# A change to a kernel

A Trainium2 kernel in raw Bass for eight cores. Each change is traced through the code before it is run; then its result is given, and at the end why.

## The inputs

From the reference program:

~~~python
D_MODEL = 1024
BATCH = 1
SEQ = 2048
DEPTH = 1
DN_HEADS = 4
DN_HEAD_DIM = 128
DN_WIDTH = DN_HEADS * DN_HEAD_DIM
CONV_WIDTH = 4
CHUNK = 64
DA_HEADS = 4
DA_QK_DIM = 64
DA_V_DIM = 2 * DA_QK_DIM
DA_WIDTH = DA_HEADS * DA_V_DIM
DA_QK_WIDTH = DA_HEADS * 2 * DA_QK_DIM
LAYER_INDEX = 0
LAMBDA_INIT = 0.8 - 0.6 * math.exp(-0.3 * LAYER_INDEX)
Q_BLOCK = 128
EPS = 1e-6
NEG_INF = -1e30
IN_SPLITS = (3 * DN_WIDTH, DN_WIDTH, DN_HEADS, DN_HEADS,
             DA_QK_WIDTH, DA_QK_WIDTH, DA_WIDTH, DA_WIDTH,
             D_MODEL, D_MODEL)
N_IN = sum(IN_SPLITS)
IN_SPLIT_IDX = [int(i) for i in np.cumsum(IN_SPLITS)[:-1]]
kernel_name = "hybrid_gdn_diffattn_gated_merge"
_drawn_inputs = setup_inputs
def setup_inputs(seed: int = 0) -> dict:
    key = jax.random.key(seed)
    ks = jax.random.split(key, 20)
    nrm = lambda k, shape, s: jax.random.normal(k, shape, jnp.float32) * s
    dt = jnp.exp(jax.random.uniform(ks[5], (DN_HEADS,), jnp.float32,
                                    math.log(1e-3), math.log(1e-1)))
    return {
        "x": nrm(ks[0], (BATCH, SEQ, D_MODEL), 1.0),
        "norm_w": 1.0 + nrm(ks[1], (D_MODEL,), 0.02),
        "w_in": nrm(ks[2], (D_MODEL, N_IN), D_MODEL ** -0.5),
        "conv_w": nrm(ks[3], (CONV_WIDTH, 3 * DN_WIDTH), CONV_WIDTH ** -0.5),
        "a_log": jnp.log(jax.random.uniform(ks[4], (DN_HEADS,), jnp.float32, 1.0, 16.0)),
        "dt_bias": dt + jnp.log(-jnp.expm1(-dt)),
        "dn_norm_w": 1.0 + nrm(ks[6], (DN_HEAD_DIM,), 0.02),
        "q_norm_w": 1.0 + nrm(ks[7], (DA_QK_DIM,), 0.02),
        "k_norm_w": 1.0 + nrm(ks[8], (DA_QK_DIM,), 0.02),
        "lambda_q1": nrm(ks[9], (DA_QK_DIM,), 0.1),
        "lambda_k1": nrm(ks[10], (DA_QK_DIM,), 0.1),
        "lambda_q2": nrm(ks[11], (DA_QK_DIM,), 0.1),
        "lambda_k2": nrm(ks[12], (DA_QK_DIM,), 0.1),
        "da_norm_w": 1.0 + nrm(ks[13], (DA_V_DIM,), 0.02),
        "w_out_a": nrm(ks[14], (DN_WIDTH, D_MODEL), DN_WIDTH ** -0.5),
        "w_out_b": nrm(ks[15], (DA_WIDTH, D_MODEL), DA_WIDTH ** -0.5),
        "w_out": nrm(ks[16], (D_MODEL, D_MODEL), D_MODEL ** -0.5),
    }
def setup_inputs(seed=0):
    import zlib
    import numpy as np
    out = dict(_drawn_inputs(seed))
    spreads = {}
    factors = {'norm_w': 3.575,
     'dn_norm_w': 27.694,
     'q_norm_w': 8.0,
     'k_norm_w': 8.0,
     'lambda_q1': 28.768,
     'lambda_k1': 43.231,
     'lambda_k2': 34.456,
     'da_norm_w': 35.109,
     'lambda_q2': 8.0}
    for name, (base, spread) in spreads.items():
        noise = np.random.default_rng([zlib.crc32(name.encode()), seed]).standard_normal(out[name].shape)
        drawn = base * np.exp(spread * noise) if base else spread * noise
        out[name] = __import__('jax').numpy.asarray(drawn.astype(out[name].dtype))
    for name, factor in factors.items():
        out[name] = (out[name] * factor).astype(out[name].dtype)
    return out
~~~

## The kernel

This version passes the check below. Parts that the changes do not touch are left out, as marked.

~~~python
from contextlib import ExitStack
import numpy as np
import concourse.bass as bass
from concourse import mybir
F32 = mybir.dt.float32
F32R = mybir.dt.float32r
BF16 = mybir.dt.bfloat16
ALU = mybir.AluOpType
ACT = mybir.ActivationFunctionType
AX_X = mybir.AxisListType.X
P = 128
CORES = 8
D_MODEL = 1024
SEQ = 2048
OWN = SEQ // CORES
HEADS = 4
HEAD = 128
QK = 64
WIDTH = HEADS * HEAD
KT = D_MODEL // P
TT = SEQ // P
OT = OWN // P
NB = 512
# ... lines 24 to 27 left out
CHAN_RAW = 3
CHAN_FIRST = (WIDTH, WIDTH + P)
COL_AB = 4 * WIDTH
COL_Q = COL_AB + 2 * HEADS
COL_K = COL_Q + WIDTH
COL_V = COL_K + WIDTH
# ... lines 34 to 39 left out
def split3(nc, out, w_hi, w_lo, x_hi, x_lo, first, last):
    nc.tensor.matmul(out, w_hi, x_hi, start=first, stop=False)
    nc.tensor.matmul(out, w_hi, x_lo, start=False, stop=False)
    return nc.tensor.matmul(out, w_lo, x_hi, start=False, stop=last)
class Constants:
    MADE = ("ident", "tri_incl", "ident_b")
    def __init__(self, nc, k, ins, ctx):
        self.nc, self.k, self.ins = nc, k, ins
        sem = lambda n: ctx.enter_context(nc.semaphore("const_" + n))
        self.s_norm, self.s_cols, self.s_query = sem("norm_loaded"), sem("columns_loaded"), sem("query_column_scaled")
        self.s_fill, self.s_made = sem("filled"), sem("made")
# ... lines 51 to 74 left out
class Stored:
    def __init__(self, nc, ctx):
        sem = lambda n: ctx.enter_context(nc.semaphore("stored_" + n))
        self.norm, self.v, self.convs = ([sem(f"{n}{i}") for i in range(2)] for n in ("keys_queries", "values", "convs"))
        self.rows = [sem(f"rows{i}") for i in range(4)]
        self.norm_end, self.v_end = [(TT + OT) // 2 * 32] * 2, [TT // 2 * 16] * 2
# ... lines 81 to 83 left out
class Decay:
    V = ("bias", "neg", "abs", "max0", "one_plus", "g_pos", "g", "b_plus", "beta")
    A = ("exp_a", "exp_abs", "exp_b", "ln", "eg", "erest", "elast")
    def __init__(self, nc, k, ins, ctx, ps):
        self.nc, self.k, self.ins, self.ps = nc, k, ins, ps
        sem = lambda n: ctx.enter_context(nc.semaphore("dc_" + n))
        sb = lambda n, s: ctx.enter_context(nc.sbuf_tensor("dc_" + n, s, F32))
        self.a_log, self.dt_b = sb("a_log", [P, HEADS]), sb("dt_bias", [P, HEADS])
        self.y, self.ab, self.e, self.eb, self.half = (sb(n, [P, HEADS, TT]) for n in ("y", "abs", "e", "eb", "half"))
        self.ones, self.gt = sb("ones", [P, P]), k.gt
        self.s_ld, self.s_v, self.s_a, self.s_mm, self.s_m = (sem(n) for n in ("loaded", "vector_done", "scalar_done", "summed", "masks"))
# ... lines 95 to 159 left out
def phase_attn_proj(nc, k, ins, h_hi, h_lo, w_in, q_s, k_s, v_s):
# ... lines 161 to 163 left out
    PIECE = 2
    PIECES = KT // PIECE
    RING = 4
    LOGITS = 2 * HEADS
    VW = LOGITS + WIDTH
    VH = VW // 2
    DECAY_TILE = TT + 2
    V_, K_, Q_ = range(3)
# ... lines 172 to 175 left out
    with ExitStack() as ctx:
        const = Constants(nc, k, ins, ctx)
        sem = lambda n: ctx.enter_context(nc.semaphore("ap_" + n))
        sb = lambda n, s, d=F32: ctx.enter_context(nc.sbuf_tensor("ap_" + n, s, d))
        w_raw = k.w_stage[:, 0:KT * VW].rearrange("p (j c n) -> p j c n", j=PIECES, c=PIECE)
        w_hi, w_lo = sb("w_hi", [P, KT, VW], F32R), sb("w_lo", [P, KT, VW], F32R)
# ... lines 182 to 189 left out
        ps = ctx.enter_context(nc.psum_tensor("ap_ps", [P, RING, NB], F32))
# ... lines 191 to 193 left out
        s_whi, s_wlo = sem("w_hi_ready"), sem("w_lo_ready")
# ... lines 195 to 206 left out
        cols = {K_: COL_K, V_: COL_V, Q_: COL_Q}
# ... lines 208 to 216 left out
        def _(sp):
            def load_w(cat):
                for j in range(PIECES):
                    rows = slice(j * PIECE, (j + 1) * PIECE)
                    if cat:
                        sp.wait_ge(s_wlo, (cat - 1) * PIECES + j + 1)
                    at = LOGITS if cat == V_ else 0
# ... lines 224 to 344 left out
        def _(dve):
# ... lines 346 to 363 left out
            def x_lo(t):
                for b in range(TB):
                    dve.wait_ge(s_xhi, t * TB + b + 1)
                    for i in range(CB):
                        c = b * CB + i
                        h = h_hi[:, c, t * P:(t + 1) * P].bitcast(F32)
                        last = nc.vector.scalar_tensor_tensor(h_lo[:, c, t * P:(t + 1) * P], psT[:, b, i * P:(i + 1) * P],
# ... lines 371 to 415 left out
        def _(pe):
# ... lines 417 to 435 left out
            for n, (cat, t) in enumerate(tiles):
                rows = slice(t * P, (t + 1) * P)
# ... lines 438 to 468 left out
def phase_chan_proj(nc, k, h_hi, h_lo, w_in, a_s, qa_s, z_s, g_s):
# ... lines 470 to 472 left out
    RAW, RING, ROWS = CHAN_RAW, 2, 4
    LAG = 2
# ... lines 475 to 484 left out
    turns = []
# ... lines 486 to 499 left out
    for u, turn in enumerate(turns):
        turn.at = u
# ... lines 502 to 507 left out
    with ExitStack() as ctx:
        sem = lambda n: ctx.enter_context(nc.semaphore("cp_" + n))
        sb = lambda n, s, d=F32: ctx.enter_context(nc.sbuf_tensor("cp_" + n, s, d))
# ... lines 511 to 520 left out
        ps = ctx.enter_context(nc.psum_tensor("cp_ps", [P, BANKS * NB], F32))
# ... lines 522 to 524 left out
        s_whi, s_wlo, s_mm = sem("w_hi_ready"), sem("w_lo_ready"), sem("projected")
# ... lines 526 to 533 left out
        def bank(turn, back=0, start=0):
            at = turn.lead - back + start
# ... lines 536 to 541 left out
        def _(sp):
# ... lines 543 to 551 left out
            for u in range(len(turns) + LAG + 1):
# ... lines 553 to 555 left out
                done = turns[u - LAG - 1] if LAG + 1 <= u else None
# ... lines 557 to 739 left out
class Steps:
    def __init__(self, names):
        self.names = names
        self.per_pass = len(names)
    def after(self, passes, name):
        return passes * self.per_pass + self.names.index(name) + 1
def phase_delta(nc, k, ins, a_s, qa_s, z_s, q_s, k_s, v_s):
    Q = NB // P
    PASSES, LAST = TG, TG - 1
    GROUPS = 2
    PER = PASSES // GROUPS
    OWN0 = Q - OT
    STREAMS = range(HEADS)
    PK = HEADS * Q
    GK = PER * PK
    BLK = 32
    HALF = P // 2
    STEPS = BLK - 2
# ... lines 758 to 764 left out
    at = lambda t, i: t // Q % PER * PK + i * Q + t % Q
    own = lambda t: t >= TT - OT
    with ExitStack() as ctx:
        sem = lambda n: ctx.enter_context(nc.semaphore("dl_" + n))
        sb = lambda n, s, d=F32: ctx.enter_context(nc.sbuf_tensor("dl_" + n, s, d))
# ... lines 770 to 772 left out
        K, KT_ = sb("K", [P, PASSES, HEADS, Q, P]), sb("KT", [P, PASSES, HEADS, Q, P])
        V = sb("V", [P, PER, HEADS, Q, P])
        early = k.early_loads
# ... lines 776 to 801 left out
        s_rows, s_in, s_sub, s_fwd, s_out = sem("rows_gathered"), sem("blocks_in"), sem("blocks_started"), sem("substituted"), sem("blocks_out")
# ... lines 803 to 806 left out
        s_ks, s_r, s_pv, s_vn, s_ps, s_S = sem("keys_state"), sem("residual"), sem("new_values"), sem("new_values_copied"), sem("state_product"), sem("state_added")
# ... lines 808 to 811 left out
        rows = lambda ap, n=Q: ap[:, None, :].to_broadcast([P, n, P])
        cols = lambda ap, n=Q: ap[:, :, None].to_broadcast([P, n, P])
# ... lines 814 to 857 left out
        def _(pool):
# ... lines 859 to 862 left out
            def decay_own_keys():
                for i in STREAMS:
                    pool.wait_ge(s_tk, upto(LAST, i))
                    keys = K[:, LAST, i, OWN0:Q]
# ... lines 867 to 967 left out
        def _(dve):
# ... lines 969 to 980 left out
            def blocks_in(g):
                dve.wait_ge(s_rows, (g + 1) * PER * (P // BLK))
                nc.vector.transpose(A[:, :, :], rows_in[:, :, :].rearrange("p k i -> p i k")).then_inc(s_in, 1)
                dve.wait_ge(s_in, g + 1)
                nc.vector.tensor_scalar(T[:, :, :], A[:, :, :], -1.0, None, ALU.mult).then_inc(s_sub, 1)
# ... lines 986 to 988 left out
            def substitute(g, j):
# ... lines 990 to 993 left out
                nc.vector.tensor_tensor(part, A[:, j + 1:BLK, j:j + 1].to_broadcast(shape), T[:, j:j + 1, 0:j].to_broadcast(shape), ALU.mult).then_inc(s_fwd, 1)
                dve.wait_ge(s_fwd, before + 1)
                nc.vector.tensor_tensor(T[:, j + 1:BLK, 0:j], T[:, j + 1:BLK, 0:j], part, ALU.subtract).then_inc(s_fwd, 1)
            def blocks_out(g):
                dve.wait_ge(s_fwd, 2 * (g + 1) * STEPS)
# ... lines 999 to 1010 left out
            def residual(t):
                n, q = t // Q, t % Q
                dve.wait_ge(s_v[n], HEADS * 16)
                for i in STREAMS:
                    dve.wait_ge(s_ks, t * HEADS + i + 1)
                    v = V[:, n % PER, i, q, :]
                    nc.vector.scalar_tensor_tensor(v, bankKS(i), neg_eg[:, i, t:t + 1], v, ALU.mult, ALU.add).then_inc(s_r, 1)
            def state(t):
                for i in STREAMS:
                    dve.wait_ge(s_ps, t * HEADS + i + 1)
                    nc.vector.scalar_tensor_tensor(S[:, i], S[:, i], k.elast[:, i, t:t + 1], bankS(i), ALU.mult, ALU.add).then_inc(s_S, 1)
# ... lines 1022 to 1045 left out
            for t in range(EARLY, TT):
                residual(t)
                state(t)
                if t == LAST * Q + 1:
                    for i in STREAMS:
                        dve.wait_ge(s_aqk, i + 1)
                        nc.vector.tensor_tensor(flat(AT[:, i]), psB[i][:, 0:OWN], flat(DI[:, i]), ALU.mult).then_inc(s_at, 1)
            for i in STREAMS:
# ... lines 1054 to 1056 left out
                nc.vector.tensor_scalar(ss[:, i], ss[:, i], 1.0 / HEAD, EPS, ALU.mult, ALU.add).then_inc(s_ms, 1)
            for i in STREAMS:
                dve.wait_ge(s_rr, i + 1)
                nc.vector.tensor_tensor(on[:, i], oS[:, i], cols(rr[:, i], OT), ALU.mult).then_inc(s_on, 1)
            for i in STREAMS:
                dve.wait_ge(s_to, i + 1)
                dve.wait_ge(s_q, 2 * HEADS * 16)
                nc.vector.scalar_tensor_tensor(flat(oz[:, i]), psA[i][:, 0:OWN], dnw[:, 0:1], flat(Z[:, i]), ALU.mult, ALU.mult).then_inc(s_oz, 1)
            dve.wait_ge(early.s_b, 16)
            nc.vector.tensor_copy(early.bias[:, :], bias_in).then_inc(early.s_bias, 1)
        @block.tensor
        def _(pe):
# ... lines 1069 to 1140 left out
            def state(t):
                n, q = t // Q, t % Q
                g = group(n)
                for i in STREAMS:
                    if t == 0:
                        pe.wait_ge(s_state, 1)
                    else:
                        pe.wait_ge(s_S, t * HEADS - HEADS + i + 1)
                    nc.tensor.matmul(bankKS(i), KT_[:, n, i, q, :], S[:, i], start=True, stop=True).then_inc(s_ks, 1)
                for i in STREAMS:
# ... lines 1151 to 1154 left out
                    nc.tensor.matmul(bankV(i), Y[g][:, at(t, i), :], V[:, n % PER, i, q, :], start=True, stop=True).then_inc(s_pv, 1)
# ... lines 1156 to 1188 left out
            pe.wait_ge(s_S, EARLY * HEADS)
# ... lines 1190 to 1197 left out
class Early:
    HALF_KEYS = SEQ // 2
    def tiles(self, nc, all_phases, ctx):
        sb = lambda n, s, d=F32R: ctx.enter_context(nc.sbuf_tensor("early_" + n, s, d, side="right"))
        with ExitStack() as before:
            dl = lambda n, s: before.enter_context(nc.sbuf_tensor("dl_" + n, s, F32, side="right"))
# ... lines 1204 to 1213 stand in the diff
        self.s_k = [[sem(f"k{h}_half{x}_loaded") for x in range(2)] for h in range(HEADS)]
        self.s_q, self.s_b, self.s_bias, self.s_v = sem("q_loaded"), sem("bias_loaded"), sem("bias_copied"), [sem("v_loaded0"), sem("v_loaded1")]
    def load_keys(self, sp, k_s, h, tile):
        for x in range(2):
            keys = slice(x * self.HALF_KEYS, (x + 1) * self.HALF_KEYS)
            for part in range(2):
                sp.dma_start(tile[part * QK:(part + 1) * QK, :, keys].bitcast(F32),
                             k_s[part, h][:, keys].rearrange("(c r) t -> r c t", c=2)).then_inc(self.s_k[h][x], 16)
    def load_values(self, sp, v_s, h, tile):
        sp.dma_start(tile, v_s[:, h * HEAD:(h + 1) * HEAD].rearrange("(t p) n -> p t n", p=P)).then_inc(self.s_v[h % 2], 16)
    def load_queries(self, sp, q_s):
        for part, tile in ((0, self.q), (1, self.q_low)):
            for half in range(2):
                for c in range(2):
                    sp.dma_start(tile[half * QK:(half + 1) * QK, :, c, :].bitcast(F32),
                                 q_s[part, :, c * QK:(c + 1) * QK, :].rearrange("h r t -> r h t")).then_inc(self.s_q, 16)
# ... lines 1230 to 1243 stand in the diff
        name, row = self.ROWS[j]
        sp.dma_start(self.rows[:, j % self.RAW, :], ins[name][row * P:(row + 1) * P, :]).then_inc(self.s_rows[j % self.RAW], 16)
    def load_gates(self, sp, g_s, n):
        both = g_s.rearrange("(b n) p t -> n p b t", b=2)[n]
        sp.dma_start(self.gates[:, n % self.GATES], both).then_inc(self.s_gates[n % self.GATES], 16)
def phase_attention(nc, k, ins, q_s, k_s, v_s, z_s, g_s):
    GB = OT
    STEPS = HEADS * GB
    LAG = 6
    EBUF = 3
# ... lines 1254 to 1257 left out
    cu = lambda b, c: sum(chunks(x) for x in range(b)) + c
    CU = cu(STEPS, 0)
    CHUNKS = [(b, c) for b in range(STEPS) for c in range(chunks(b))]
    GROUPS = STEPS // GB
    S_RING, A_RING, W_RING, O_RING, G_RING = 2, 2, 4, 1, 2
    turns = []
# ... lines 1264 to 1266 left out
        turns.append(dict(main=t if t < CU else None, tail=t - LAG if t >= LAG else None, step=t // per,
                          begins=t % per == 0, ends=t % per == per - 1, out=None, group={}))
    for y in range(CU, CU + 10):
        turns.append(dict(main=None, tail=y, step=None, begins=False, ends=False, out=None, group={}))
    due = []
    for turn in turns:
# ... lines 1273 to 1282 left out
        if turn["step"] is not None:
# ... lines 1284 to 1287 left out
    tails = {t["tail"]: i for i, t in enumerate(turns) if t["tail"] is not None}
    GROUP_TURN = dict(clamp=0, squares=1, mean=2, normalise=4, transpose=5, gate=6, split=7)
    for b in range(STEPS):
        i = tails[cu(b, chunks(b) - 1) + 2] + 1
        turns[i]["out"] = b
# ... lines 1293 to 1298 stand in the diff
    OVERFLOW = float(np.finfo(np.float32).max) * SHRINK * SHRINK
    CLAMP = 1.92e19
    with ExitStack() as ctx:
# ... lines 1302 to 1308 stand in the diff
        Z = sb("Z", [P, 2, GB, P])
        E = sb("E", [P, EBUF, 2, SEQ])
# ... lines 1311 to 1313 left out
        oacc, sq, oz = sb("oacc", [P, G_RING, GB, HEAD]), sb("sq", [P, GB, HEAD]), sb("oz", [P, GB, P])
        o_hi, o_lo = (lambda g: k.ahead.o[:, g, 0, :]), (lambda g: k.ahead.o[:, g, 1, :])
        ss, r, fits = sb("ss", [P, GB]), sb("r", [P, GB]), sb("fits", [P, GB])
        neg = sb("neg", [P, P], BF16)
        negf = E[:, EBUF - 1, 0, 0:P]
# ... lines 1319 to 1325 stand in the diff
        s_z = [sem("z_loaded0"), sem("z_loaded1")]
        s_q, s_k, s_v, s_bias = early.s_q, early.s_k, early.s_v, early.s_bias
        s_c, s_cst, s_lam, s_lamx = sem("constants_loaded"), sem("mask_made"), sem("lambda_step"), sem("lambda_exp")
        s_S, s_mx, s_ex = sem("scores"), sem("chunk_max"), sem("chunk_exp")
        s_fc, s_f, s_sc, s_cb = sem("factor_step"), sem("factor_exp"), sem("scaled"), sem("combined")
        s_tr, s_ev, s_pv, s_os = sem("weights_transposed"), sem("weights_evacuated"), sem("values_added"), sem("block_out")
# ... lines 1332 to 1337 stand in the diff
            def load_z(h):
                sp.dma_start(Z[:, h % 2].rearrange("p q t -> p (q t)"), z_s[HEADS + h]).then_inc(s_z[h % 2], 16)
            for j, name in enumerate(("lambda_q1", "lambda_k1", "lambda_q2", "lambda_k2")):
                sp.dma_start(lam_in[:, j, :], ins[name].rearrange("(o d) -> o d", o=1).to_broadcast([P, QK])).then_inc(s_c, 16)
            with nc.allow_non_contiguous_dma(reason="one weight per partition, once"):
                sp.dma_start(danw[:, :], ins["da_norm_w"].rearrange("(p o) -> p o", o=1)).then_inc(s_c, 16)
            early.load_values(sp, v_s, 1, V[1])
            load_z(0)
            load_z(1)
            early.load_keys(sp, k_s, 2, keys2)
            for row in range(k.ahead.RAW):
                k.ahead.load_row(sp, ins, row)
            for h in range(HEADS):
                if h + 2 < HEADS:
                    if h == 0:
                        sp.wait_ge(s_S, 2 * cu(GB, 0))
                        early.load_keys(sp, k_s, HEADS - 1, early.keys[0])
                    sp.wait_ge(s_pv, W_RING + cu(GB * (h + 1), 0))
                    early.load_values(sp, v_s, h + 2, V[h % 2])
                if h == 1:
                    for n in range(k.ahead.GATES):
                        k.ahead.load_gates(sp, g_s, n)
# ... lines 1360 to 1365 stand in the diff
            pool.wait_ge(s_cst, 1)
            nc.gpsimd.affine_select(out=negf, in_=negf, compare_op=ALU.is_ge, fill=NEG, base=0,
# ... lines 1368 to 1372 left out
            def scale(y):
                b, c = CHUNKS[y]
                s, cols = b % EBUF, slice(c * NB, c * NB + width(b, c))
                if c == 0:
                    pool.wait_ge(s_fc, FC.after(b, "F0"))
                nc.gpsimd.tensor_tensor(E[:, s, 0, cols], E[:, s, 0, cols], F[:, s, 0, c:c + 1].to_broadcast([P, width(b, c)]),
                                        ALU.mult).then_inc(s_sc, 1)
            def rstd(g):
                pool.wait_ge(s_ms, g + 1)
                nc.gpsimd.tensor_tensor(r[:, :], ss[:, :], k.minus_half[:, 0:GB], ALU.pow).then_inc(s_r, 1)
            def out_lo(g):
                pool.wait_ge(s_ohi, g + 1)
                nc.gpsimd.tensor_tensor(o_lo(g), oz[:, :, :].rearrange("p q t -> p (q t)"), o_hi(g).bitcast(F32),
                                        ALU.subtract).then_inc(s_olo, 1)
# ... lines 1387 to 1394 left out
        def _(act):
            act.sem_inc(s_ex, 2 * S_RING)
# ... lines 1397 to 1405 left out
            def exps(x):
                b, c = CHUNKS[x]
                if c == 0:
                    act.wait_ge(s_tr, 1 + cu(max(b - EBUF + 1, 0), 0))
                act.wait_ge(s_mx, x + 1)
                for comp in range(2):
                    nc.scalar.activation(E[:, b % EBUF, comp, c * NB:c * NB + width(b, c)], psS[:, x % S_RING, comp, 0:width(b, c)],
                                                ACT.Exp, bias=negm[:, b % EBUF, comp, c:c + 1], accum_out=l[:, b % EBUF, comp, c:c + 1]).then_inc(s_ex, 1)
            def evacuate(y):
# ... lines 1415 to 1417 left out
                nc.scalar.activation(aT[:, y % W_RING, 0:n, :], psA[:, y % A_RING, 0:n, :], ACT.Copy).then_inc(s_ev, 1)
            def squares(g):
                act.wait_ge(s_cl, g + 1)
                nc.scalar.activation(sq[:, :, :], sq[:, :, :], ACT.Square, scale=SHRINK).then_inc(s_sq, 1)
# ... lines 1422 to 1427 stand in the diff
                if turn["tail"] is not None and 0 <= turn["tail"] - 1 < CU:
                    evacuate(turn["tail"] - 1)
                if turn["main"] is not None:
                    exps(turn["main"])
                if turn is turns[2]:
# ... lines 1433 to 1438 stand in the diff
        def _(dve):
            def lambda_sums():
                dve.wait_ge(s_c, 5 * 16)
                nc.vector.tensor_tensor(lam_p[:, :, :], lam_in[:, 0::2, :], lam_in[:, 1::2, :], ALU.mult).then_inc(s_lam, 1)
                dve.wait_ge(s_lam, 1)
                nc.vector.tensor_reduce(lam_s[:, :], lam_p[:, :, :], AX_X, ALU.add).then_inc(s_lam, 1)
                nc.vector.tensor_scalar(danw[:, :], danw[:, :], 1.0 - LAMBDA_INIT, None, ALU.mult).then_inc(s_lam, 1)
            def lambda_weight():
                dve.wait_ge(s_lamx, 1)
                nc.vector.tensor_tensor(coef[:, 1:2], lam_s[:, 1:2], lam_s[:, 0:1], ALU.subtract).then_inc(s_lam, 1)
# ... lines 1449 to 1453 left out
            def maxima(x):
                b, c = CHUNKS[x]
                dve.wait_ge(s_S, 2 * (x + 1))
                nc.vector.tensor_reduce(negm[:, b % EBUF, :, c], psS[:, x % S_RING, :, 0:width(b, c)], AX_X,
                                        ALU.max, negate=True).then_inc(s_mx, 1)
            def factor_step(name, b):
                s, n, p = b % EBUF, chunks(b), b
                wide = lambda ap: ap[:, s, :, None].to_broadcast([P, 2, n])
                if name == "M":
                    dve.wait_ge(s_mx, cu(b + 1, 0))
                    nc.vector.tensor_reduce(M[:, s, :], negm[:, s, :, 0:n], AX_X, ALU.min).then_inc(s_fc, 1)
                if name == "fl":
                    dve.wait_ge(s_f, 2 * (p + 1))
                    dve.wait_ge(s_ex, 2 * (S_RING + cu(b + 1, 0)))
                    nc.vector.tensor_tensor(fl[:, s, :, 0:n], f[:, s, :, 0:n], l[:, s, :, 0:n], ALU.mult).then_inc(s_fc, 1)
# ... lines 1469 to 1474 left out
                if name == "F0":
                    dve.wait_ge(s_fc, FC.after(p, "rL"))
                    nc.vector.tensor_scalar(F[:, s, 0, 0:n], f[:, s, 0, 0:n], rL[:, s, 0:1], None, ALU.mult).then_inc(s_fc, 1)
                if name == "F1":
                    nc.vector.tensor_scalar(F[:, s, 1, 0:n], f[:, s, 1, 0:n], rL[:, s, 1:2], coef[:, 1:2], ALU.mult, ALU.mult).then_inc(s_fc, 1)
            def combine(y):
                b, c = CHUNKS[y]
                s, cols = b % EBUF, slice(c * NB, c * NB + width(b, c))
# ... lines 1483 to 1485 left out
                nc.vector.scalar_tensor_tensor(E[:, s, 0, cols], E[:, s, 1, cols], F[:, s, 1, c:c + 1], E[:, s, 0, cols],
                                               ALU.mult, ALU.add).then_inc(s_cb, 1)
            def block_out(b):
# ... lines 1489 to 1491 left out
                dve.wait_ge(s_pv, W_RING + cu(b + 1, 0))
                nc.vector.tensor_copy(oacc[:, g % G_RING, b % GB, :], psO[:, b % O_RING, 0:HEAD]).then_inc(s_os, 1)
            def clamp(g):
                dve.wait_ge(s_os, O_RING + GB * g + GB)
                nc.vector.tensor_scalar(sq[:, :, :], oacc[:, g % G_RING], CLAMP, -CLAMP, ALU.min, ALU.max).then_inc(s_cl, 1)
            def mean(g):
# ... lines 1498 to 1505 left out
                nc.vector.tensor_scalar(ss[:, :], ss[:, :], 1.0 / (HEAD * SHRINK * SHRINK), EPS, ALU.mult, ALU.add).then_inc(s_ms, 1)
            def normalise(g):
                n = g
                dve.wait_ge(s_r, 1 + n + 1)
                nc.vector.tensor_tensor(fits[:, :], fits[:, :], r[:, :], ALU.mult).then_inc(s_rf, 1)
                dve.wait_ge(s_rf, n + 1)
                nc.vector.tensor_tensor(oacc[:, g % G_RING], oacc[:, g % G_RING], fits[:, :, None].to_broadcast([P, GB, HEAD]), ALU.mult).then_inc(s_on, 1)
            def gate(g):
                n = g
                dve.wait_ge(s_ot, G_RING + n + 1)
# ... lines 1516 to 1521 stand in the diff
                if turn["main"] is not None:
                    maxima(turn["main"])
                if turn is turns[2]:
                    lambda_sums()
                if turn is turns[3]:
# ... lines 1527 to 1529 left out
                if turn["tail"] is not None and turn["tail"] < CU:
                    combine(turn["tail"])
                for name, b in turn["factor_after_combine"]:
                    factor_step(name, b)
# ... lines 1534 to 1539 stand in the diff
            pe.wait_ge(s_q, QUERY_DMAS * 16)
            pe.sem_inc(s_tr, 1)
            pe.sem_inc(s_pv, W_RING)
            pe.sem_inc(s_ot, G_RING)
            def scores(x):
                b, c = CHUNKS[x]
                h, w = head(b), width(b, c)
                if b % GB == 0 and c % 2 == 0:
                    pe.wait_ge(s_k[h][c // 2], KEY_DMAS * 16)
                keys = slice(c * NB, c * NB + w)
# ... lines 1550 to 1553 left out
                for comp in range(2):
                    out = psS[:, x % S_RING, comp, 0:w]
                    pe.wait_ge(s_ex, 2 * (x) + comp + 1)
# ... lines 1557 to 1560 left out
                    nc.tensor.matmul(out, q_low[:, h, comp, qcol], kk[h][:, comp, keys], start=False, stop=True).then_inc(s_S, 1)
# ... lines 1562 to 1580 left out
            def out_transpose(g):
                pe.wait_ge(s_on, g + 1)
                pe.wait_ge(s_oz, 1 + g)
# ... lines 1584 to 1589 stand in the diff
                    scores(turn["main"] + 1)
                if turn["tail"] is not None and 0 <= turn["tail"] - 2 < CU:
                    values(turn["tail"] - 2)
                if turn["tail"] is not None and turn["tail"] < CU:
# ... lines 1594 to 1599 stand in the diff
    NT = D_MODEL // P
    TILES = TC // P
    HALVES = D_MODEL // NB
    UNITS = TILES * HALVES
# ... lines 1604 to 1620 stand in the diff
        s_mm, s_add, s_st = sem("out_projected"), sem("residual_added"), sem("stored")
# ... lines 1622 to 1644 stand in the diff
            sp.wait_ge(s_st, TILES * 16)
        @block.gpsimd
        def _(pool):
            def merge(n):
                pool.wait_ge(s_t, n + 1)
# ... lines 1650 to 1656 stand in the diff
                merge(n)
        @block.scalar
# ... lines 1659 to 1693 stand in the diff
                dve.wait_ge(s_mm, u + 1)
# ... lines 1695 to 1727 stand in the diff
    scratch = lambda name, shape: nc.dram_tensor(name, shape, F32, kind="Internal").ap()
    q_s = scratch("q_s", (2, HEADS, P, OWN))
    k_s = scratch("k_s", (2, HEADS, P, SEQ))
    v_s = scratch("v_s", (SEQ, WIDTH))
    a_s = scratch("a_s", (2 * HEADS, SEQ, HEAD))
    qa_s = scratch("qa_s", (HEADS, OWN, HEAD))
    z_s = scratch("z_s", (2 * HEADS, P, OWN))
    g_s = scratch("g_s", (2 * D_MODEL // P, P, OWN))
    with ExitStack() as ctx:
        sb = lambda n, s, d=F32: ctx.enter_context(nc.sbuf_tensor(n, s, d))
# ... lines 1738 to 1748 left out
        k.early_loads = Early()
        k.early_loads.semaphores(nc, ctx)
# ... lines 1751 to 1754 left out
        sb = lambda n, s, d=F32: masks.enter_context(nc.sbuf_tensor(n, s, d))
        k.gt, k.not_up_b = sb("gt", [P, P]), sb("not_up_b", [P, NB // P, P], BF16)
        with ExitStack() as pc:
            sb = lambda n, s, d=F32: pc.enter_context(nc.sbuf_tensor(n, s, d))
            h_hi, h_lo = sb("h_hi", [P, KT, SEQ], F32R), sb("h_lo", [P, KT, SEQ], F32R)
            k.w_stage = sb("w_stage", [P, KT * (WIDTH + 2 * HEADS)])
            k.chan_raw = k.w_stage[:, 0:CHAN_RAW * KT * P].rearrange("p (i c n) -> p i c n", i=CHAN_RAW, c=KT)
            phase_attn_proj(nc, k, ins, h_hi, h_lo, ins["w_in"], q_s, k_s, v_s)
            phase_chan_proj(nc, k, h_hi, h_lo, ins["w_in"], a_s, qa_s, z_s, g_s)
        early_tiles = ExitStack()
# ... lines 1765 to 1771 stand in the diff
_WEIGHTS = ['norm_w', 'w_in', 'conv_w', 'a_log', 'dt_bias', 'dn_norm_w', 'q_norm_w', 'k_norm_w', 'lambda_q1',
            'lambda_k1', 'lambda_q2', 'lambda_k2', 'da_norm_w', 'w_out_a', 'w_out_b', 'w_out']
def kernel(**inputs):
# ... lines 1775 to 1782 left out
    for core in range(CORES):
        ahead = SEQ - OWN * (core + 1)
# ... lines 1785 to 1789 left out
    ins = {name: nc.dram_tensor("in_" + name, a.shape, _mybir.dt.from_np(a.dtype), kind="ExternalInput").ap()
# ... lines 1791 to 1795 left out
~~~

## The check

Each version is built for the chip and then run in the instruction-level simulator with its race detector on. The run must end, and the outputs must be finite and agree with the reference within bounds. A version can fail by a data race, a semaphore race, a deadlock, NaN or inf, wrong values, a read of memory that it has not written, or a refusal by the build. The simulator fills memory that was never written with NaN and refuses most reads of bytes that still belong to an earlier tile. The race detector takes semaphore waits and drains, with what follows from them, as order. Queue order serves between TensorE's matmuls and transposes, except in the row-tile case below; on another engine it does not order a compute instruction's write after an earlier compute instruction's read, whatever the distance. It also counts as data races, when nothing orders them, two engines on one PSUM bank and 32-partition quadrant, reads included; two matmuls from different row tiles of one tiling mode into one bank and quadrant; and two Pool instructions in which different Q7 cores both read or both write the same 16 partitions, the cores being counted from each operand's start partition. A wait on an engine's compute instruction covers its earlier compute instructions. Most reads of SBUF or PSUM bytes last written under another tensor's name are refused, padding included.

## Change 1, to the kernel above

~~~diff
--- before.py
+++ after.py
@@ -1204,10 +1204,11 @@
             gk, blk = 2 * HEADS * TT // 4, 32
             self.dl_levels = dl("Yc", [P, gk, blk]), dl("T5", [P, 2, gk * blk // 2])
             self.dl = dl("Y0", [P, gk, P]), dl("LT1", [P, gk, P]), dl("X", [P, gk, P // 2]),                 *(dl(n, [P, gk, blk]) for n in ("rows", "Xc", "A", "T"))
-        self.o_delta = all_phases.enter_context(nc.sbuf_tensor("early_o_delta", [P, HEADS, 2, OWN], F32R, side="right"))
-        self.keys = [sb("keys0", [P, 2, SEQ]), sb("keys1", [P, 2, SEQ])]
+        lasting = lambda n, s, d=F32R: all_phases.enter_context(nc.sbuf_tensor("early_" + n, s, d, side="right"))
+        self.o_delta = lasting("o_delta", [P, HEADS, 2, OWN])
+        self.keys = [lasting("keys0", [P, 2, SEQ]), lasting("keys1", [P, 2, SEQ])]
+        self.q, self.q_low = lasting("q", [P, HEADS, 2, OWN]), lasting("q_low", [P, HEADS, 2, OWN])
         self.values = sb("values", [P, TT, HEAD], F32)
-        self.q, self.q_low = sb("q", [P, HEADS, 2, OWN]), sb("q_low", [P, HEADS, 2, OWN])
         self.bias = sb("bias", [P, SEQ], BF16)
     def semaphores(self, nc, ctx):
         sem = lambda n: ctx.enter_context(nc.semaphore("early_" + n))
@@ -1230,14 +1231,21 @@
     def load_bias(self, sp, key_bias, bias_in):
         sp.dma_start(bias_in, key_bias.to_broadcast([P, SEQ])).then_inc(self.s_b, 16)
 class Ahead:
-    RAW, GATES = 8, 4
+    RAW, GATES, BRANCH = 8, 4, WIDTH // P
     ROWS = [(name, j) for name, n in (("w_out_a", WIDTH // P), ("w_out_b", WIDTH // P), ("w_out", D_MODEL // P)) for j in range(n)]
-    def __init__(self, nc, ctx):
+    def __init__(self, nc, ctx, early):
         sb = lambda n, s, d=F32: ctx.enter_context(nc.sbuf_tensor("ahead_" + n, s, d))
         sem = lambda n: ctx.enter_context(nc.semaphore("ahead_" + n))
         self.rows = sb("rows", [P, self.RAW, D_MODEL])
         self.o = sb("o", [P, HEADS, 2, OWN], F32R)
         self.gates = sb("gates", [P, self.GATES, 2, OWN])
+        self.keys2 = sb("keys2", [P, 2, SEQ], F32R)
+        rows = lambda tile: tile[:, :, :].rearrange("p a (b d) -> p (a b) d", d=D_MODEL)
+        low = [tile[:, :, :, :].rearrange("p h c t -> p (h c t)").rearrange("p (r d) -> p r d", d=D_MODEL) for tile in (early.q, early.q_low)]
+        self.branch_hi = lambda b, c, cols=slice(0, D_MODEL): rows(early.keys[1 - b])[:, c, cols]
+        self.branch_lo = lambda b, c, cols=slice(0, D_MODEL): low[c // 2][:, c % 2, cols] if b else rows(self.keys2)[:, c, cols]
+        self.psum = ctx.enter_context(nc.psum_tensor("ahead_psum", [P, 4, NB], F32))
+        self.branch_a = lambda n: self.psum[:, n // 2, n % 2 * OWN:(n % 2 + 1) * OWN]
         self.s_rows = [sem(f"row{i}_loaded") for i in range(self.RAW)]
         self.s_gates = [sem(f"gates{i}_loaded") for i in range(self.GATES)]
     def load_row(self, sp, ins, j):
@@ -1293,6 +1301,18 @@
         if b % GB == GB - 1:
             for name, late in GROUP_TURN.items():
                 turns[i + late]["group"][name] = b // GB
+    BRANCH = k.ahead.BRANCH
+    drain = CU
+    for turn in turns:
+        turn["high"], turn["low"], turn["branch"] = [], [], []
+    for j in range(BRANCH):
+        at = [i for i, turn in enumerate(turns) if turn["step"] == STEPS - BRANCH + j and turn["main"] is not None]
+        turns[at[2]]["high"].append(j)
+        turns[drain + 3 + j]["high"].append(BRANCH + j)
+        turns[drain + 1 + j]["low"].append(j)
+        turns[drain + 6 + j // 2]["low"].append(BRANCH + j)
+    for n in range(KT):
+        turns[drain + 5 + n]["branch"].append(n)
     FC = Steps(("M", "fl", "L", "rL", "F0", "F1"))
     KEY_DMAS, QUERY_DMAS = 2, 8
     SHRINK = 2.0 ** -4
@@ -1302,7 +1322,7 @@
         sem = lambda n: ctx.enter_context(nc.semaphore("at_" + n))
         sb = lambda n, s, d=F32: ctx.enter_context(nc.sbuf_tensor("at_" + n, s, d))
         early = k.early_loads
-        keys2 = sb("keys2", [P, 2, SEQ], F32R)
+        keys2 = k.ahead.keys2
         kk = [early.keys[0], early.keys[1], keys2, early.keys[0]]
         V = [early.values[:, :, :], sb("V", [P, TT, HEAD])[:, :, :]]
         q, q_low, bias = early.q, early.q_low, early.bias
@@ -1319,7 +1339,7 @@
         lam_in, lam_p = (E[:, EBUF - 1, 1, a * QK:b * QK].rearrange("p (j d) -> p j d", d=QK) for a, b in ((0, 4), (4, 6)))
         lam_s, coef = sb("lam_s", [P, 2]), sb("coef", [P, 2])
         danw = sb("danw", [P, 1])
-        psS = ctx.enter_context(nc.psum_tensor("at_psS", [P, S_RING, 2, NB], F32))
+        psS = k.ahead.psum[:, :, :].rearrange("p (s c) n -> p s c n", c=2)
         psA = ctx.enter_context(nc.psum_tensor("at_psA", [P, A_RING, 4, P], F32))
         psO = ctx.enter_context(nc.psum_tensor("at_psO", [P, O_RING, NB], F32))
         psT = ctx.enter_context(nc.psum_tensor("at_psT", [P, GB, P], F32))
@@ -1332,6 +1352,7 @@
         s_cl, s_rf = sem("clamped"), sem("rstd_masked")
         s_sq, s_msum, s_ms, s_r, s_on, s_ot, s_oz = sem("squared"), sem("summed"), sem("mean"), sem("rstd"), sem("normed"), sem("out_transposed"), sem("gated")
         s_ohi, s_olo = sem("out_hi"), sem("out_lo")
+        s_whi, s_wlo = sem("branch_weights_hi"), sem("branch_weights_lo")
         block = ctx.enter_context(nc.Block())
         @block.sync
         def _(sp):
@@ -1360,6 +1381,9 @@
                 if 1 <= h < HEADS - 1:
                     sp.wait_ge(s_oz, 1 + h)
                     load_z(h + 1)
+            for j in range(2 * BRANCH):
+                sp.wait_ge(s_wlo, j + 1)
+                k.ahead.load_row(sp, ins, k.ahead.RAW + j)
         @block.gpsimd
         def _(pool):
             nc.gpsimd.memset(negf, 0.0).then_inc(s_cst, 1)
@@ -1422,6 +1446,13 @@
             def out_hi(g):
                 act.wait_ge(s_oz, 1 + g + 1)
                 nc.scalar.activation(o_hi(g), oz[:, :, :].rearrange("p q t -> p (q t)"), ACT.Copy).then_inc(s_ohi, 1)
+            def row_hi(j):
+                if j == 0:
+                    act.wait_ge(s_S, 2 * cu(2 * GB, 0))
+                if j == BRANCH:
+                    act.wait_ge(s_S, 2 * CU)
+                act.wait_ge(k.ahead.s_rows[j], 16)
+                nc.scalar.activation(k.ahead.branch_hi(j // BRANCH, j % BRANCH), k.ahead.rows[:, j, :], ACT.Copy).then_inc(s_whi, 1)
             for turn in turns:
                 if turn["begins"] and 1 <= turn["step"] <= STEPS:
                     factor_exp(turn["step"] - 1)
@@ -1433,6 +1464,8 @@
                     lambda_exp()
                 if "squares" in turn["group"]:
                     squares(turn["group"]["squares"])
+                for j in turn["high"]:
+                    row_hi(j)
                 if "split" in turn["group"]:
                     out_hi(turn["group"]["split"])
         @block.vector
@@ -1516,6 +1549,13 @@
                 dve.wait_ge(s_z[g % 2], (g // 2 + 1) * 16)
                 dve.wait_ge(s_olo, 1 + n)
                 nc.vector.scalar_tensor_tensor(oz[:, :, :], psT[:, :, :], danw[:, 0:1], Z[:, g % 2], ALU.mult, ALU.mult).then_inc(s_oz, 1)
+            def row_lo(j):
+                if j == 0:
+                    dve.wait_ge(s_S, 2 * CU)
+                b, c = j // BRANCH, j % BRANCH
+                dve.wait_ge(s_whi, j + 1)
+                nc.vector.tensor_tensor(k.ahead.branch_lo(b, c), k.ahead.rows[:, j, :], k.ahead.branch_hi(b, c).bitcast(F32),
+                                        ALU.subtract).then_inc(s_wlo, 1)
             for turn in turns:
                 if turn["out"] is not None:
                     block_out(turn["out"])
@@ -1534,6 +1574,8 @@
                 for name, run in (("clamp", clamp), ("mean", mean), ("normalise", normalise), ("gate", gate)):
                     if name in turn["group"]:
                         run(turn["group"][name])
+                for j in turn["low"]:
+                    row_lo(j)
         @block.tensor
         def _(pe):
             pe.wait_ge(s_bias, 1)
@@ -1584,6 +1626,15 @@
                 for j in range(GB):
                     last = nc.tensor.transpose(psT[:, j, :], oacc[:, g % G_RING, j, :], k.ident[:, :])
                 last.then_inc(s_ot, 1)
+            def branch(n):
+                if n == 0:
+                    pe.wait_ge(s_ex, 2 * (S_RING + CU))
+                    pe.wait_ge(s_wlo, BRANCH)
+                o = k.early_loads.o_delta
+                cols = slice(n * P, (n + 1) * P)
+                for c in range(BRANCH):
+                    split3(nc, k.ahead.branch_a(n), k.ahead.branch_hi(0, c, cols), k.ahead.branch_lo(0, c, cols),
+                           o[:, c, 0, :], o[:, c, 1, :], c == 0, c == BRANCH - 1)
             scores(0)
             for turn in turns:
                 if turn["main"] is not None and turn["main"] + 1 < CU:
@@ -1594,6 +1645,8 @@
                     transpose(turn["tail"])
                 if "transpose" in turn["group"]:
                     out_transpose(turn["group"]["transpose"])
+                for n in turn["branch"]:
+                    branch(n)
 def phase_output(nc, k, ins, g_s, out):
     TC = OWN
     KA = WIDTH // P
@@ -1604,17 +1657,19 @@
     RING, RAW = Ahead.GATES, Ahead.RAW
     ROWS = Ahead.ROWS
     PIECES = len(ROWS)
-    on_pool = lambda j: j < RAW and j % 3 == 2
+    FIRST = 2 * KA
+    on_pool = lambda j: j in (FIRST + 2, FIRST + 5)
     with ExitStack() as ctx:
         sem = lambda n: ctx.enter_context(nc.semaphore("out_" + n))
         sb = lambda n, s, d=F32: ctx.enter_context(nc.sbuf_tensor("out_" + n, s, d))
-        w_hi, w_lo = sb("w_hi", [P, PIECES, D_MODEL], F32R), sb("w_lo", [P, PIECES, D_MODEL], F32R)
-        y, y_hi, y_lo = sb("y", [P, 2, TC]), sb("y_hi", [P, NT, TC], F32R), sb("y_lo", [P, NT, TC], F32R)
+        w_hi, w_lo = sb("w_hi", [P, NT, D_MODEL], F32R), sb("w_lo", [P, NT, D_MODEL], F32R)
+        y = sb("y", [P, 2, TC])
+        y_hi, y_lo = (k.ahead.keys2[:, half, :].rearrange("p (n t) -> p n t", t=TC) for half in range(2))
         raw = lambda j: k.ahead.rows[:, j % RAW, :]
         xt = raw
-        o, gates = (k.early_loads.o_delta, k.ahead.o), k.ahead.gates
-        psY = ctx.enter_context(nc.psum_tensor("out_psY", [P, RING, 2, TC], F32))
-        psX = ctx.enter_context(nc.psum_tensor("out_psX", [P, UNITS, NB], F32))
+        o, gates = k.ahead.o, k.ahead.gates
+        psY = ctx.enter_context(nc.psum_tensor("out_psY", [P, RING, NB], F32))
+        psX = k.ahead.psum
         s_x = sem("x_loaded")
         s_whi, s_lo_v, s_lo_p = sem("w_hi_ready"), sem("w_lo_ready_vector"), sem("w_lo_ready_pool")
         s_y, s_t, s_sum, s_yhi, s_ylo = sem("branches_projected"), sem("gated"), sem("merged"), sem("y_hi_ready"), sem("y_lo_ready")
@@ -1622,23 +1677,20 @@
         block = ctx.enter_context(nc.Block())
         x = ins["x"]
         def wait_split(engine, j):
-            engine.wait_ge(s_lo_p if on_pool(j) else s_lo_v, sum(on_pool(i) == on_pool(j) for i in range(j + 1)))
+            engine.wait_ge(s_lo_p if on_pool(j) else s_lo_v, sum(on_pool(i) == on_pool(j) for i in range(FIRST, j + 1)))
         def split_lo(engine, op, j, done):
-            engine.wait_ge(s_whi, j + 1)
-            op.tensor_tensor(w_lo[:, j, :], raw(j), w_hi[:, j, :].bitcast(F32), ALU.subtract).then_inc(done, 1)
+            c = j - FIRST
+            engine.wait_ge(s_whi, c + 1)
+            op.tensor_tensor(w_lo[:, c, :], raw(j), w_hi[:, c, :].bitcast(F32), ALU.subtract).then_inc(done, 1)
         @block.sync
         def _(sp):
-            for j in range(RAW, PIECES):
-                wait_split(sp, j - RAW)
-                k.ahead.load_row(sp, ins, j)
-                if j >= PIECES - (NT - RING):
-                    n = j - PIECES + NT
-                    sp.wait_ge(s_sum, n - RING + 1)
-                    k.ahead.load_gates(sp, g_s, n)
             for i in range(TILES):
-                wait_split(sp, RAW + i)
+                wait_split(sp, FIRST + i)
                 tok = SEQ - OWN + i * P
                 sp.dma_start(xt(i), x[tok:tok + P, :]).then_inc(s_x, 16)
+            for n in range(RING, NT):
+                sp.wait_ge(s_sum, n - RING + 1)
+                k.ahead.load_gates(sp, g_s, n)
             for i in range(TILES):
                 sp.wait_ge(s_add, (i + 1) * HALVES)
                 sp.dma_start(out[i * P:(i + 1) * P, :], xt(i)).then_inc(s_st, 16)
@@ -1650,7 +1702,7 @@
                 if n >= 2:
                     pool.wait_ge(s_ylo, n - 1)
                 nc.gpsimd.tensor_tensor(y[:, n % 2, :], gates[:, n % RING, 0, :], gates[:, n % RING, 1, :], ALU.add).then_inc(s_sum, 1)
-            for j in range(RAW):
+            for j in range(FIRST, PIECES):
                 if on_pool(j):
                     split_lo(pool, nc.gpsimd, j, s_lo_p)
             for n in range(NT):
@@ -1659,35 +1711,37 @@
         def _(act):
             def row_hi(j):
                 act.wait_ge(k.ahead.s_rows[j % RAW], (j // RAW + 1) * 16)
-                nc.scalar.activation(w_hi[:, j, :], raw(j), ACT.Copy).then_inc(s_whi, 1)
+                nc.scalar.activation(w_hi[:, j - FIRST, :], raw(j), ACT.Copy).then_inc(s_whi, 1)
             def y_high(n):
                 act.wait_ge(s_sum, n + 1)
                 nc.scalar.activation(y_hi[:, n, :], y[:, n % 2, :], ACT.Copy).then_inc(s_yhi, 1)
-            for j in range(RAW):
+            for j in range(FIRST, FIRST + NT // 2):
                 row_hi(j)
             for n in range(NT):
                 y_high(n)
-                row_hi(RAW + n)
+                if n < NT // 2:
+                    row_hi(FIRST + NT // 2 + n)
         @block.vector
         def _(dve):
             def gated(n):
+                dve.wait_ge(k.ahead.s_gates[n % RING], (n // RING + 1) * 16)
+                nc.vector.tensor_tensor(gates[:, n % RING, 0], k.ahead.branch_a(n), gates[:, n % RING, 0], ALU.mult)
                 dve.wait_ge(s_y, n + 1)
-                dve.wait_ge(k.ahead.s_gates[n % RING], (n // RING + 1) * 16)
-                nc.vector.tensor_tensor(gates[:, n % RING], psY[:, n % RING], gates[:, n % RING], ALU.mult).then_inc(s_t, 1)
+                nc.vector.tensor_tensor(gates[:, n % RING, 1], psY[:, n % RING, 0:TC], gates[:, n % RING, 1], ALU.mult).then_inc(s_t, 1)
             def y_low(n):
                 dve.wait_ge(s_yhi, n + 1)
                 dve.wait_ge(s_sum, n + 1)
                 nc.vector.tensor_tensor(y_lo[:, n, :], y[:, n % 2, :], y_hi[:, n, :].bitcast(F32), ALU.subtract).then_inc(s_ylo, 1)
-            for j in range(RAW):
-                if not on_pool(j):
-                    split_lo(dve, nc.vector, j, s_lo_v)
+            mine = [j for j in range(FIRST, PIECES) if not on_pool(j)]
+            for j in mine[:2]:
+                split_lo(dve, nc.vector, j, s_lo_v)
             for n in range(NT):
                 gated(n)
                 if n:
                     y_low(n - 1)
-                    split_lo(dve, nc.vector, RAW + n - 1, s_lo_v)
+                if 2 + n < len(mine):
+                    split_lo(dve, nc.vector, mine[2 + n], s_lo_v)
             y_low(NT - 1)
-            split_lo(dve, nc.vector, PIECES - 1, s_lo_v)
             dve.wait_ge(s_x, TILES * 16)
             for u in range(UNITS):
                 i, cols = u // HALVES, slice(u % HALVES * NB, (u % HALVES + 1) * NB)
@@ -1695,33 +1749,26 @@
                 nc.vector.tensor_tensor(xt(i)[:, cols], psX[:, u, :], xt(i)[:, cols], ALU.add).then_inc(s_add, 1)
         @block.tensor
         def _(pe):
-            def branch(n, b):
+            def branch(n):
                 if n >= RING:
                     pe.wait_ge(s_t, n - RING + 1)
                 cols = slice(n * P, (n + 1) * P)
                 for c in range(KA):
-                    j = b * KA + c
-                    if n == 0:
-                        wait_split(pe, j)
-                    last = split3(nc, psY[:, n % RING, b, :], w_hi[:, j, cols], w_lo[:, j, cols],
-                                  o[b][:, c, 0, :], o[b][:, c, 1, :], c == 0, c == KA - 1)
-                if b:
-                    last.then_inc(s_y, 1)
+                    last = split3(nc, psY[:, n % RING, 0:TC], k.ahead.branch_hi(1, c, cols), k.ahead.branch_lo(1, c, cols),
+                                  o[:, c, 0, :], o[:, c, 1, :], c == 0, c == KA - 1)
+                last.then_inc(s_y, 1)
             def project(u):
                 tok, cols = slice(u // HALVES * P, (u // HALVES + 1) * P), slice(u % HALVES * NB, (u % HALVES + 1) * NB)
+                pe.wait_ge(s_t, 2 * (u + 1))
                 for c in range(NT):
                     if u == 0:
                         pe.wait_ge(s_ylo, c + 1)
-                        wait_split(pe, 2 * KA + c)
+                        wait_split(pe, FIRST + c)
                     last = split3(nc, psX[:, u, :], y_hi[:, c, tok], y_lo[:, c, tok],
-                                  w_hi[:, 2 * KA + c, cols], w_lo[:, 2 * KA + c, cols], c == 0, c == NT - 1)
+                                  w_hi[:, c, cols], w_lo[:, c, cols], c == 0, c == NT - 1)
                 last.then_inc(s_mm, 1)
-            for b in range(2):
-                for n in range(RING):
-                    branch(n, b)
-            for n in range(RING, NT):
-                for b in range(2):
-                    branch(n, b)
+            for n in range(NT):
+                branch(n)
             for u in range(UNITS):
                 project(u)
 def build(nc, ins, out):
@@ -1765,7 +1812,7 @@
         k.early_loads.tiles(nc, ctx, early_tiles)
         phase_delta(nc, k, ins, a_s, qa_s, z_s, q_s, k_s, v_s)
         masks.close()
-        k.ahead = Ahead(nc, ctx)
+        k.ahead = Ahead(nc, ctx, k.early_loads)
         phase_attention(nc, k, ins, q_s, k_s, v_s, z_s, g_s)
         early_tiles.close()
         phase_output(nc, k, ins, g_s, out)
~~~

### Trace

1. Hunks in order.
   - `Early.tiles`: `keys0`, `keys1`, `q`, `q_low` move to the all-phases stack, and `values` now follows `q_low`.
   - `Ahead`: new `keys2` and four-bank `psum`; views `branch_hi`, `branch_lo`, `branch_a`.
   - Attention turns gain `high`, `low`, `branch`; `keys2` and `psS` become views; new `s_whi`, `s_wlo`.
   - SP reloads rows 8 to 15; ACT gains `row_hi`; DVE gains `row_lo`; PE gains `branch`.
   - Output: `w_hi`/`w_lo` shrink to NT rows; `y_hi`/`y_lo` live in `keys2`; `psY` becomes [P,4,512]; `psX` is `ahead.psum`; `on_pool` is now rows 10 and 13.
   - Output: SP order, Pool range, ACT order, DVE `gated` and split order, and PE `branch`/`project` are rewritten.
   - `build`: `Ahead` takes `early`.

2. Right-side addresses.
   - The `dl` tiles lie, in KiB from the edge: Yc 0-4, T5 4-8, Y0 8-24, LT1 24-40, X 40-48, rows 48-52, Xc 52-56, A 56-60, T 60-64.
   - `o_delta` 0-8 and the keys 8-40 are unchanged. `q` moves from 48-56 to 40-48 (X), `q_low` from 56-64 to 48-56 (rows, Xc), and `values` from 40-48 to 56-64 (A, T). `bias` stays at 64-68.
   - Do the delta-phase loads still wait for the right last readers? Those SP lines are left out, so the printed code does not decide it.

3. View shapes. `keys` is 2×2048 = 4096 fp32, giving four rows of 1024. `q` is 4·2·256 = 2048, giving two rows, and `low[c // 2][:, c % 2]` covers c = 0..3. `keys2[:, half]` is 2048 = 8×256 for `y_hi`/`y_lo`. All fit.

4. PSUM. Attention holds 4 (`psum`) + 2 (`psA`) + 1 + 1 = 8 banks. Output holds 4 + 4 = 8. `branch_a(n)` uses bank n//2, half n%2. Does the second group's start hurt the first? The Trainium skill's PSUM page says that such a start clears bits over the bank and leaves the data; group 2k is finished before 2k+1 starts, so its sum stays.

5. `row_hi` over live keys?
   - Rows 0 to 3 write `keys[1]`, after `act.wait_ge(s_S, 2 * cu(2 * GB, 0))`, which covers all scores of heads 0 and 1. Head 1 is the last user of that tile.
   - Rows 4 to 7 write `keys[0]` after 2·CU, so head 3 is finished.
   - `row_lo(0)` waits for 2·CU before it writes `keys2`. The later `q`/`q_low` writes follow that same wait. Closed.

6. Attention progress.
   - At turns CU+1..CU+4 DVE does lows 0..3, needing `s_whi` 1..4, which ACT produced in steps 4..7.
   - ACT does highs 4..7 at CU+3..CU+6. DVE does lows 4,5 at CU+6 and 6,7 at CU+7, needing at most 8. These ACT waits need only loaded rows and PE scores.
   - PE `branch(0)` at CU+5 waits for `s_wlo` ≥ 4, which DVE gives at CU+4, and for `s_ex` ≥ 2(2+CU): the initial 4 plus 2 per chunk makes exactly that. Each exp waited for its maximum, so both readers of `psS` have finished before PE writes.

7. Reload. SP waits `s_wlo` j+1, then loads row 8+j into slot j. The subtract that gives this value read the slot and followed the ACT read. `s_rows` reaches 32, which output `row_hi` awaits through (8//8+1)·16. Closed.

8. Space in output, in KiB: right side 8+32+16 = 56; `Ahead` 32+8+8+16 = 64; output tiles 32+32+2 = 66. The sum is 186 before the small constants. Attention's tiles only change owner. The output phase shrinks, since two 64 KiB weight tiles become 32 KiB each.

9. Output `gated`. The first product has no increment and the second raises `s_t`; a wait on the second covers the first. Pool's merge waits for `s_t` n+1 and reads both halves. SP reloads gates slot 0 after `s_sum` ≥ 1. `project(0)` waits for `s_t` ≥ 2 and, by c = 7, for `s_ylo` ≥ 8; `project(3)` waits for `s_t` ≥ 8, covering n = 6 and 7 in bank 3. Closed.

10. Output split order on each engine. NT = 1024//128 = 8, FIRST = 8.
    - ACT: `for j in range(FIRST, FIRST + NT // 2)` gives rows 8, 9, 10, 11, so `s_whi` = 4. Then `y_high(0)`, `row_hi(12)`, `y_high(1)`, `row_hi(13)`, and so on.
    - DVE: rows 8 and 9; `gated(0)`; row 11; `gated(1)`; `y_low(0)`; row 12.
    - Pool: the loop `for j in range(FIRST, PIECES)` runs `split_lo` for 10 and then 13, and only afterwards comes `for n in range(NT)` with `merge(n)`.

11. Can Pool pass row 13? `c = j - FIRST` = 5, so `engine.wait_ge(s_whi, c + 1)` asks for 6. Row 10 asks for 3 and passes. The sixth increment is `row_hi(13)`, issued on ACT after `y_high(0)` and `y_high(1)`.
    - `y_high(0)` begins with `act.wait_ge(s_sum, n + 1)`, that is `s_sum` ≥ 1.
    - The only increment of `s_sum` is in `merge`, on Pool, behind row 13's split.
    - `s_whi` therefore stays at 4, with ACT waiting for Pool and Pool for ACT.

12. Does another line feed either semaphore? `s_whi` here is the output phase's own `w_hi_ready`, raised only in ACT's `row_hi`. The attention semaphore of the same Python name is another object. `s_sum` starts unraised in the printed code. The wait happens on every schedule.

13. Consequence elsewhere: DVE performs `gated(0)`, row 11 (`s_whi` ≥ 4) and `gated(1)`, then waits in `y_low(0)` for `s_yhi` ≥ 1. SP waits for `s_sum` ≥ 1 to load gates 4. PE reaches `branch(6)`, which needs `s_t` ≥ 3, and waits. No engine can release the pair.

14. Weighing: the attention additions are ordered by `s_S`, `s_ex`, `s_whi` and `s_wlo`. The moved right-side tiles leave an unseen possibility of an earlier race. The cycle between Pool's split of row 13 and ACT's `y_high(0)` is certain and comes from printed lines, so the forecast is a run that stops in the output phase.

Verdict before the run: it deadlocks (chance of passing: 3 in 100).

### Result

The version deadlocked.

~~~text
DeadlockException: Deadlock detected!
simulate(): machine quiescent with 55 timeline(s) still parked — deadlock:
  core 0 I-9724: parked on SemWait { wait: SyncWait { sync_type: semaphore, id: 132, ant_name: Some("out_merged"), wait_mode: sem_ge_imm, wait_value: Some(1), wait_reg: None }, receive_overhead_ns: 0 }
  core 0 I-9741: parked on SemWait { wait: SyncWait { sync_type: semaphore, id: 137, ant_name: Some("out_w_hi_ready"), wait_mode: sem_ge_imm, wait_value: Some(6), wait_reg: None }, receive_overhead_ns: 35 }
  core 0 I-9775: parked on SemWait { wait: SyncWait { sync_type: semaphore, id: 132, ant_name: Some("out_merged"), wait_mode: sem_ge_imm, wait_value: Some(1), wait_reg: None }, receive_overhead_ns: 8 }
[cut]
~~~

## Trying a fix

Step 11 found it: `out_w_hi_ready` wanting 6 is Pool's row 13 split; the two `out_merged` waits for 1 fit ACT's `y_high(0)` and SP's gate load. The remainder is cut. Pool's pre-merge rows must precede `y_high(0)` on ACT; rows 10 and 11 do.

~~~diff
--- before.py
+++ after.py
@@ -1659,5 +1659,5 @@
     PIECES = len(ROWS)
     FIRST = 2 * KA
-    on_pool = lambda j: j in (FIRST + 2, FIRST + 5)
+    on_pool = lambda j: j in (FIRST + 2, FIRST + 3)
     with ExitStack() as ctx:
         sem = lambda n: ctx.enter_context(nc.semaphore("out_" + n))
~~~

Pool now needs `s_whi` 3 and 4, both given before `y_high(0)`. DVE takes rows 8, 9, then 12 to 15 after `gated(0)` to `gated(3)`; each needs only merges already fed. The counts in `wait_split` follow `on_pool`: six on DVE, two on Pool. The remaining risk is a race over the right-side tiles that moved beneath the delta loads, whose waits are left out; it weighs moderately against a pass. Chance of passing: 77 in 100.

The patched version passed the check.

The run confirms that the cycle is gone and that the moved tiles raise no fault in the check; it was not run on a chip. The patch cures the fault and adds no wait. It gives up only the division of rows: 11 goes to Pool, 13 to DVE. Splitting row 13 on Pool after `merge(1)` would also break the cycle. The risk over delta loads rested on left-out lines.

## Why change 1 failed

Each engine executes its own waits in program order, so a wait placed ahead of a loop may only ask for a count that the producer reaches without that loop. Before the change, `on_pool` chose among rows 0 to 7, and ACT's `for j in range(RAW)` made all eight high parts before `y_high(0)`. A chip would hang too, since the waits can never be met; the Trainium skill's page on debugging hangs lists unsatisfiable semaphore waits as a cause.

The trace in hindsight. Steps 10 and 11 decided it, and step 12's separation of the two semaphores called `s_whi` is confirmed by the name `out_w_hi_ready`. Step 2 rested on left-out lines: whether the delta-phase loads respect the moved `q`, `q_low` and `values`. The patched version leaves those tiles alone and passed, which settles the doubt for the check only. Step 13's downstream waits on DVE and PE are not in the printed part of the message. The trace named no second fault, and the run of the patched version showed none.

To carry over. When work on one engine stands before a loop while its producer on another engine is interleaved with that loop's consumers, compare the awaited count with what the producer can raise before its first wait that needs, directly or through further engines, that loop to run. Here that was 6 against 4.
